# A change to a kernel

A Trainium2 kernel in raw Bass. Each change is traced through the code before it is run; then its result is given, and at the end why.

## The inputs

From the reference program:

~~~python
D_MODEL = 1024
BATCH = 1
SEQ = 512
DEPTH = 1
MEM_LEN = 256
HEAD_DIM = 64
A_HEADS = 8
A_KV_HEADS = 2
A_HALF_WIN = 128
B_HEADS = 8
B_BRANCHES = ((128, 1), (512, 4), (2048, 16))
MIX_WIDTH = (A_HEADS + B_HEADS) * HEAD_DIM
IN_SIZES = (A_HEADS * HEAD_DIM, A_KV_HEADS * HEAD_DIM, A_KV_HEADS * HEAD_DIM,
            B_HEADS * HEAD_DIM, B_HEADS * HEAD_DIM, B_HEADS * HEAD_DIM)
N_BUCKETS = 32
MAX_DISTANCE = 1024
X_HEADS = 4
X_HEAD_DIM = D_MODEL // X_HEADS
N_GROUPS = 4
EXPERTS_PER_GROUP = 8
TOP_K = 2
D_EXPERT = 512
ALPHA = (2.0 * DEPTH) ** 0.25
BETA = (8.0 * DEPTH) ** -0.25
LN_EPS = 1e-5
NEG = -1e30
kernel_name = "hybrid_dilated_window_moe_encoder"
~~~

The reference program's inputs, by name, type and shape:

~~~text
x: float32 [1, 512, 1024]
mem: float32 [1, 256, 1024]
ln_in_g: float32 [1024]
ln_in_b: float32 [1024]
w_in: float32 [1, 1024, 2304]
rel_bias: float32 [32, 16]
sink_a: float32 [1, 8]
norm_a_g: float32 [1, 512]
norm_b_g: float32 [1, 512]
w_out: float32 [1, 1024, 1024]
ln1_g: float32 [1, 1024]
ln1_b: float32 [1, 1024]
xq: float32 [1, 1024, 1024]
xkv: float32 [1, 1024, 2048]
xo: float32 [1, 1024, 1024]
ln2_g: float32 [1, 1024]
ln2_b: float32 [1, 1024]
w_group: float32 [1, 1024, 4]
b_group: float32 [1, 4]
w_router: float32 [1, 1024, 32]
b_router: float32 [1, 32]
w_gate: float32 [1, 4, 8, 1024, 512]
w_up: float32 [1, 4, 8, 1024, 512]
w_down: float32 [1, 4, 8, 512, 1024]
ln3_g: float32 [1, 1024]
ln3_b: float32 [1, 1024]
~~~

## The kernel

This version passes the check below. Parts that the changes do not touch are left out, as marked.

~~~python
from contextlib import ExitStack
import concourse.bass as bass
from concourse import mybir
F32 = mybir.dt.float32
F32R = mybir.dt.float32r
BF16 = mybir.dt.bfloat16
I32 = mybir.dt.int32
U32 = mybir.dt.uint32
ALU = mybir.AluOpType
ACT = mybir.ActivationFunctionType
AX = mybir.AxisListType.X
P = 128
# ... lines 13 to 15 left out
NT = SEQ // P
# ... lines 17 to 29 left out
UNIT = 4096
# ... lines 31 to 35 left out
PLAN = [("memT", 4, "BB", None), ("xk", 8, "AD", None), ("bias", 2, "DD", None), ("xv", 2, "AD", None),
        ("hT", 4, "BB", None), ("xv", 1, "A", None), ("hT", 4, "BB", None), ("xv", 1, "D", None), ("qa", 4, "AD", None), ("ka", 1, "A", None), ("va", 1, "D", None), ("qb", 4, "AD", None),
# ... lines 38 to 59 left out
PAIRS = [("A", j) for j in range(4)] + [("B", j) for j in range(4)]
def head_of(pair, hb):
    group, j = PAIRS[pair]
    return 2 * j + hb + (8 if group == "B" else 0)
def keys_of(pair, tile):
    if PAIRS[pair][0] == "B":
        return list(range(NT))
    return [k for k in (tile - 1, tile, tile + 1) if 0 <= k < NT]
def build(nc, x, mem, ln_in_g, ln_in_b, w_in, rel_bias, sink_a, norm_a_g, norm_b_g, w_out, ln1_g, ln1_b,
          xq, xkv, xo, ln2_g, ln2_b, w_group, b_group, w_router, b_router, w_gate, w_up, w_down,
          ln3_g, ln3_b, bucket_onehot, band_mask, out):
    y_dram = nc.dram_tensor("y_dram", (2 * SEQ, D), F32, kind="Internal").ap()
    bias_dram = nc.dram_tensor("bias_dram", (16, 1024), F32, kind="Internal").ap()
    wk = lambda w, a, b: w[0, :, a:b].rearrange("(k p) n -> p k n", p=P)
    slab_src = {"xk0": wk(xkv, 0, 512), "xk1": wk(xkv, 512, 1024), "xv0": wk(xkv, 1024, 1536),
                "xv1": wk(xkv, 1536, 2048), "qa": wk(w_in, 0, 512), "kava": wk(w_in, 512, 768),
                "qb": wk(w_in, 768, 1280), "kb": wk(w_in, 1280, 1792), "vb": wk(w_in, 1792, 2304),
                "wo0": wk(w_out, 0, 512), "wo1": wk(w_out, 512, 1024), "xq0": wk(xq, 0, 512),
                "xq1": wk(xq, 512, 1024), "xo0": wk(xo, 0, 512), "xo1": wk(xo, 512, 1024)}
    gate_src = w_gate.rearrange("a g e (k p) n -> (a g e) p k n", p=P)
    up_src = w_up.rearrange("a g e (k p) n -> (a g e) p k n", p=P)
    down_src = w_down.rearrange("a g e (k p) n -> (a g e) p k n", p=P)
    with ExitStack() as ctx:
        def sb(name, shape, dt=F32):
            return ctx.enter_context(nc.sbuf_tensor(name, shape, dt))
        def sem(name):
            return ctx.enter_context(nc.semaphore(name))
        PS = ctx.enter_context(nc.psum_tensor("PS", [P, 8, 512], F32))
        arena = -(-nc.sbuf_base // 32) * 32
        units = sb("units", [P, 6 * UNIT])
        R2 = sb("R2", [P, 4096])
        Q = sb("Q", [P, 9216])
        def parts(name, start, floats):
            return nc.alloc_sbuf_tensor_at(name, [P, floats], F32R, offset=arena + 4 * start, align_bytes=32)
        unit = lambda u: units[:, u * UNIT:(u + 1) * UNIT]
        slab = lambda s: unit(SLABS.index(s) % STAGES).rearrange("p (k n) -> p k n", k=KC)
        w_lo = parts("w_lo", 0, STAGES * UNIT)
        w_hi = parts("w_hi", STAGES * UNIT, 2 * UNIT)
        slab_lo = lambda i: w_lo[:, (i % STAGES) * UNIT:(i % STAGES + 1) * UNIT].rearrange("p (k n) -> p k n", k=KC)
        slab_hi = lambda i: w_hi[:, (i % 2) * UNIT:(i % 2 + 1) * UNIT].rearrange("p (k n) -> p k n", k=KC)
# ... lines 100 to 107 stand in the diff
        Y = R2[:, :].rearrange("p (t f) -> p t f", t=NT)
        comb = units[:, 0:8 * D].rearrange("p (t r f) -> p t r f", t=NT, r=2)
        in_q = lambda name, start, floats: parts(name, 6 * UNIT + 4096 + start, floats)[:, :].rearrange("p (k s) -> p k s", k=KC)
        memR = Q[:, 0:2048].rearrange("p (t f) -> p t f", t=MT)
        memT_hi = in_q("memT_hi", 2048, 2048)
        memT_lo = in_q("memT_lo", 4096, 2048)
        qaT = Q[:, 0:2048].rearrange("p (j s) -> p j s", j=4)
        va = Q[:, 2560:3072].rearrange("p (t f) -> p t f", t=NT)
        qbT = Q[:, 3072:5120].rearrange("p (j s) -> p j s", j=4)
        kbT = Q[:, 5120:7168].rearrange("p (j s) -> p j s", j=4)
        qkb = Q[:, 3072:7168].rearrange("p (j s) -> p j s", j=8)
        qkb_hi = slab_hi(0)
        qkb_lo = parts("qkb_lo", 6 * UNIT + 4096 + 3072, 4096)[:, :].rearrange("p (j s) -> p j s", j=8)
        vb = Q[:, 7168:9216].rearrange("p (t f) -> p t f", t=NT)
        yT_hi = in_q("yT_hi", 0, 4096)
        yT_lo = in_q("yT_lo", 4096, 4096)
        xqT = Q[:, 4096:8192].rearrange("p (k s) -> p k s", k=KC)
        XKV = sb("XKV", [P, 4096])
        xkT = XKV[:, 0:2048].rearrange("p (k s) -> p k s", k=KC)
        xv = XKV[:, 2048:4096].rearrange("p (t f) -> p t f", t=MT)
        lnG = sb("lnG", [P, D])
        kaT = lambda g: Q[:, 2048:2560] if g == 0 else lnG[:, 0:512]
# ... lines 130 to 135 stand in the diff
        xprob = lambda h: (XW[:, 0:1024] if h % 2 == 0 else lnG[:, :]).rearrange("p (t m) -> p t m", t=NT)
        xprobT = XW[:, 1024:3072].rearrange("p (b m s) -> p b m s", b=2, m=MT)
        ident = sb("ident", [P, P])
        relb = sb("relb", [32, 16])
        nsink = sb("nsink", [P, 8])
        gains = sb("gains", [P, KC])
        stats = sb("stats", [P, NT, 2, 6])
        meanvar = sb("meanvar", [P, NT, 2])
        rstd = sb("rstd", [P, NT])
        half_neg = sb("half_neg", [P, 8])
# ... lines 146 to 152 stand in the diff
        xrsum = sb("xrsum", [P, 16])
        xrinv = sb("xrinv", [P, 16])
        h2_part = lambda i: (XKV[:, 2048 * i:2048 * i + 2048] if i < 2 else Q[:, 7168:9216]).bitcast(BF16).rearrange(
            "p (t f) -> p t f", t=NT)
        rest = Q[:, 6144:7168]
        xg = lambda s: lnG[:, 0:512] if s else Q[:, 6656:7168]
        silu = lnB[:, :].rearrange("p (b f) -> p b f", b=2)
        yrow = lambda u: Q[:, 4608 + 1024 * u:5632 + 1024 * u]
        xgT = lambda u: Q[:, 1024 * u:1024 + 1024 * u].rearrange("p (k s) -> p k s", k=KC)
        hid = Q[:, 2048:2560]
        hidT = lambda u: Q[:, 2560 + 512 * u:3072 + 512 * u].rearrange("p (k s) -> p k s", k=FC)
        in_bf16 = lambda start: Q[:, start:start + 256].bitcast(BF16).rearrange("p (t s) -> p t s", t=NT)
        pick = lambda u: in_bf16(3584 + 256 * u)
        ranked = lambda u: in_bf16(4096 + 256 * u)
        gate_w = lambda u: unit(3 * u).rearrange("p (k n) -> p k n", k=KC)
        gate_w2 = R2[:, :].rearrange("p (k n) -> p k n", k=KC)
        up_w = lambda u: unit(3 * u + 1).rearrange("p (k n) -> p k n", k=KC)
        down_w = lambda u: unit(3 * u + 2).rearrange("p (k n) -> p k n", k=FC)
        posJ = XW[:, 0:NT * COLS].rearrange("p (t c) -> p t c", t=NT)
        rankJ = XW[:, 640:640 + NT * COLS].rearrange("p (t c) -> p t c", t=NT)
        lg = XW[:, 1280:1424].rearrange("p (t c) -> p t c", t=NT)
        gsel = XW[:, 1424:1440].rearrange("p (t c) -> p t c", t=NT)
        gexp = XW[:, 1440:1456].rearrange("p (t c) -> p t c", t=NT)
        es = XW[:, 1456:1584].rearrange("p (t c) -> p t c", t=NT)
        tmp = XW[:, 1584:1712].rearrange("p (t c) -> p t c", t=NT)
        first = XW[:, 1712:1840].rearrange("p (t c) -> p t c", t=NT)
        second = XW[:, 1840:1968].rearrange("p (t c) -> p t c", t=NT)
        small = XW[:, 1968:2016].rearrange("p (n t) -> p n t", t=NT)
        countJ = XW[0:1, 2048:2048 + COLS].bitcast(I32)
        n_pairs = XW[0:1, 2210:2211].bitcast(I32)
        lev = XW[0:1, 2212:2216]
        chosen = XW[:, 2240:2304].bitcast(BF16).rearrange("p (t c) -> p t c", t=NT)
        gatew = sb("gatew", [P, NT, 2])
        router_w = sb("router_w", [P, KC, NR])
        router_b = sb("router_b", [P, NR])
        iota_e = sb("iota_e", [P, NE])
        iota_s = sb("iota_s", [P, P], BF16)
        before = sb("before", [P, P], BF16)
        ones = sb("ones", [P, P], BF16)
        numbers = sb("numbers", [P, NT, 3], BF16)
        idxf = sb("idxf", [P, 5])
        sidx = sb("sidx", [P, 2], U32)
        sidx_next = sb("sidx_next", [P, 2])
# ... lines 196 to 211 left out
        s_done, l_done, e_done, t_done, pv_done = map(sem, ["s_done", "l_done", "e_done", "t_done", "pv_done"])
        qk_hi_ok, qk_lo_ok = map(sem, ["qk_hi_ok", "qk_lo_ok"])
        pt_act, pt_dve = map(sem, ["pt_act", "pt_dve"])
        pair_ok, pair_turned = map(sem, ["pair_ok", "pair_turned"])
        sinkd_ok, sinke_ok, y_ok = map(sem, ["sinkd_ok", "sinke_ok", "y_ok"])
        ssq_ok, rms_ok, yn_ok = map(sem, ["ssq_ok", "rms_ok", "yn_ok"])
# ... lines 218 to 242 left out
        def waits_evac(eng, job):
            eng.wait_ge(evac_act, evacs("A", job))
# ... lines 245 to 269 left out
        def _(sp):
# ... lines 271 to 294 left out
            sp.wait_ge(evac_dve, evacs("D", job_of("bias", 1)))
            sp.dma_start(bias_dram, biasrow).then_inc(bias_out, 16)
            sp.wait_ge(bias_out, 16)
            sp.dma_start(XW[:, :].rearrange("p (h w) -> p h w", h=8),
                         bass.AP(bias_dram.tensor, 1 + TZ0 - P, [[1, P], [1024, 8], [1, 3 * P]])).then_inc(toep_a_in, 16)
            sp.dma_start(nsink[:, :], sink_a.partition_broadcast(P)).then_inc(small_in, 16)
# ... lines 301 to 307 left out
            for q in range(8):
                if q >= 4:
                    sp.wait_ge(l_done, 8 * (4 + q // 2 - 1))
# ... lines 311 to 325 left out
            def load_pair(pair, expert):
                for u in range(2):
                    for s in range(2):
                        sp.wait_ge(gu_done[s], pair * 2 + (u - 1))
                    if not (isinstance(pair, int) and (pair, u) == (1, 0)):
                        sp.dma_start(gate_w(u), gate_src[bass.ds(expert + u, 1)].rearrange("a p k n -> p (a k) n")).then_inc(gate_in[u], 16)
                    sp.dma_start(up_w(u), up_src[bass.ds(expert + u, 1)].rearrange("a p k n -> p (a k) n")).then_inc(up_in[u], 16)
                    for s in range(2):
                        sp.wait_ge(down_done[s], pair * 2 + (u - 1))
# ... lines 335 to 361 left out
        def _(pool):
            chain = [0]
            def link(ins):
                chain[0] += 1
                ins.then_inc(pool_chain, 1)
                pool.wait_ge(pool_chain, chain[0])
            link(nc.gpsimd.memset(ident[:, :], 0.0))
            nc.gpsimd.affine_select(out=ident[:, :], in_=ident[:, :], compare_op=ALU.not_equal, fill=1.0, base=0,
# ... lines 370 to 376 left out
            link(nc.gpsimd.memset(ones[:, :], 1.0))
# ... lines 378 to 380 left out
            def layer_rstd(n):
                t = n % NT
                pool.wait_ge(var_ok, n + 1)
                link(nc.gpsimd.tensor_scalar(rstd[:, t:t + 1], meanvar[:, t, 1:2], EPS, None, ALU.add))
                nc.gpsimd.tensor_tensor(rstd[:, t:t + 1], rstd[:, t:t + 1], half_neg[:, 0:1], ALU.pow).then_inc(rstd_ok, 1)
            def split_lo(name, pieces=range(PIECES)):
                i = SLABS.index(name)
                for c in pieces:
                    pool.wait_ge(hi_ok, PIECES * i + c + 1)
                    nc.gpsimd.tensor_tensor(piece(slab_lo(i), name, c), piece(slab(name), name, c),
                                            piece(slab_hi(i), name, c).bitcast(F32), ALU.subtract).then_inc(lo_pool, 1)
# ... lines 392 to 394 left out
            for i in range(8):
                j = i // 2 + 4 * (i % 2)
                pool.wait_ge(qk_hi_ok, i + 1)
                nc.gpsimd.tensor_tensor(qkb_lo[:, j, :], qkb[:, j, :], qkb_hi[:, j, :].bitcast(F32),
                                        ALU.subtract).then_inc(qk_lo_ok, 1)
            for g in range(2):
                pool.wait_ge(ssq_ok, NT * (g + 1))
                part = slice(NT * g, NT * g + NT)
                link(nc.gpsimd.tensor_scalar(rms[:, part], ssq[:, part], 1.0 / 512, EPS, ALU.mult, ALU.add))
                nc.gpsimd.tensor_tensor(rms[:, part], rms[:, part], half_neg[:, part], ALU.pow).then_inc(rms_ok, 1)
            def h2_parts(t):
                pool.wait_ge(parts_act, 2 * t + 1)
                nc.gpsimd.tensor_tensor(rest, H[:, t, :], h2_part(0)[:, t, :], ALU.subtract).then_inc(rest_ok, 1)
                pool.wait_ge(rest_ok, t + 1)
                pool.wait_ge(parts_act, 2 * t + 2)
                nc.gpsimd.tensor_tensor(h2_part(2)[:, t, :], rest, h2_part(1)[:, t, :], ALU.subtract).then_inc(part_ok, 1)
# ... lines 411 to 446 left out
            def first_output(t):
                pool.wait_ge(weighed_ok, t - 1)
                nc.gpsimd.tensor_tensor(H[:, t, :], H[:, t, :], comb[:, t, 0, :], ALU.add).then_inc(comb_ok, 1)
            def shift(t):
                pool.wait_ge(scaled_ok, t + 1)
                nc.gpsimd.tensor_tensor(H[:, t, :], H[:, t, :], lnB[:, :], ALU.add).then_inc(shift_ok, 1)
# ... lines 453 to 463 left out
        def _(act):
# ... lines 465 to 471 left out
            def job_copy(job, dst, src, scale=1.0):
                act.wait_ge(job_done, job + 1)
                nc.scalar.activation(dst, src, ACT.Copy, scale=scale).then_inc(evac_act, 1)
            def my_jobs(name):
                return [i for i, job in enumerate(JOBS[name]) if EVAC[job] == "A"]
            def split_hi(name):
# ... lines 478 to 482 left out
                for c in range(PIECES):
                    if i == 0:
                        act.wait_ge(first_in[c], 16)
                    if name in ("wo0", "wo1"):
                        for k in range(2 * c, 2 * c + 2):
                            last = nc.scalar.activation(slab_hi(i)[:, k, :], slab(name)[:, k, :], ACT.Copy,
                                                        scale=gains[:, k:k + 1])
                    else:
                        last = nc.scalar.activation(piece(slab_hi(i), name, c), piece(slab(name), name, c), ACT.Copy)
                    last.then_inc(hi_ok, 1)
            def tile_hi(name, i, dst, backwards=False):
                job = job_of(name, i)
                act.wait_ge(job_done, job + 1)
                nc.scalar.activation(half_tile(dst, i, backwards), PS[:, BANK[job], :].rearrange("p (c s) -> p c s", c=4),
                                     ACT.Copy).then_inc(evac_act, 1)
# ... lines 498 to 503 left out
                    split_hi(("xk1", "xv0")[i // 4])
            split_hi("xv1")
            for i in my_jobs("xv"):
                job_copy(job_of("xv", i), xv[:, i % 2, 512 * (i // 2):512 * (i // 2) + 512], PS[:, BANK[job_of("xv", i)], :])
                for j in range(2 * i, 2 * i + 4):
                    tile_hi("hT", j, aT_hi)
                if i == 0:
                    split_hi("qa")
            for i in my_jobs("qa"):
                job_copy(job_of("qa", i), flipped(qaT[:, i, :]), tiles(PS[:, BANK[job_of("qa", i)], :]), -HD ** -0.5)
                if i == 0:
                    split_hi("kava")
            split_hi("qb")
            act.wait_ge(job_done, job_of("ka", 0) + 1)
            for g in range(2):
                for part in range(2):
                    last = nc.scalar.activation(kaT(g)[HD * part:HD * part + HD, :],
                                                PS[HD * g:HD * g + HD, BANK[job_of("ka", 0)], :], ACT.Copy)
            last.then_inc(evac_act, 1)
            for i in my_jobs("qb"):
                job_copy(job_of("qb", i), flipped(qbT[:, i, :]), tiles(PS[:, BANK[job_of("qb", i)], :]), -HD ** -0.5)
                if i == 0:
                    split_hi("kb")
            for i in my_jobs("kb"):
                job_copy(job_of("kb", i), kbT[:, i, :], PS[:, BANK[job_of("kb", i)], :])
                if i == 0:
                    split_hi("vb")
            act.wait_ge(gain_in, 32)
            for i in my_jobs("vb"):
                job_copy(job_of("vb", i), vb[:, i, :], PS[:, BANK[job_of("vb", i)], :])
# ... lines 534 to 572 stand in the diff
                        sum_squares(0, t)
            for i in range(4):
                tile_hi("yT", i, yT_hi, backwards=True)
            act.wait_ge(y_ok, 8)
            for t in range(NT):
                sum_squares(1, t)
            for i in range(4, 8):
                tile_hi("yT", i, yT_hi, backwards=True)
            split_hi("wo1")
            split_hi("xq0")
            for i in range(8):
                tile_hi("h1T", i, aT_hi)
            def q_copy(i):
                job_copy(job_of("xq", i), xqT[:, i, :], PS[:, BANK[job_of("xq", i)], :], -XD ** -0.5)
            q_copy(0)
            split_hi("xq1")
            q_copy(2)
            def o_copy(h):
                for c in range(2):
                    act.wait_ge(xpv_done, 2 * h + c + 1)
                    nc.scalar.activation(yT_hi[:, 2 * h + c, :], PS[:, 6 + c, :], ACT.Copy).then_inc(xo_act, 1)
            def exps(h):
                for u in (2 * h, 2 * h + 1):
                    act.wait_ge(xm_done, u + 1)
                    if h >= 2:
                        act.wait_ge(xt_done, h - 1)
                    for i in range(2):
                        nc.scalar.activation(xprob(h)[:, 2 * (u % 2) + i, :], PS[:, u % 4, 256 * i:256 * i + 256], ACT.Exp,
                                             bias=xnmax[:, 2 * u + i:2 * u + i + 1], scale=-1.0,
                                             accum_out=xrsum[:, 2 * u + i:2 * u + i + 1]).then_inc(xe_done, 1)
            def turned(h):
# ... lines 604 to 606 left out
                nc.scalar.activation(xprobT[:, h % 2, 0, :], PS[:, 4, :], ACT.Copy).then_inc(xpt_act, 1)
# ... lines 608 to 625 left out
            def h2_parts(t):
                act.wait_ge(h_ok, 2 * NT + t + 1)
                nc.scalar.activation(h2_part(0)[:, t, :], H[:, t, :], ACT.Copy).then_inc(parts_act, 1)
                act.wait_ge(rest_ok, t + 1)
                nc.scalar.activation(h2_part(1)[:, t, :], rest, ACT.Copy).then_inc(parts_act, 1)
# ... lines 631 to 639 left out
            nc.scalar.activation(gexp, gexp, ACT.Exp).then_inc(gexp_ok, 1)
            act.wait_ge(gexp_in, 2)
            nc.scalar.activation(small[:, 4, :], small[:, 4, :], ACT.Exp).then_inc(gexp_ok, 1)
            act.wait_ge(table_ok, 1)
            pairs = act.value_load(n_pairs, min_val=NE // 2, max_val=NE // 2 * LEVELS)
            def rows_of(s, count):
                act.wait_ge(rows_done[s], count)
                nc.scalar.activation(xg(s), PS[:, 2 + s, :], ACT.Copy).then_inc(rows_ok[s], 1)
            def xgt_of(u, s, count):
                act.wait_ge(xt2_done[s], count)
                dst = xgT(u).rearrange("p (b c) s -> p c b s", b=2)[:, :, :, HALF * s:HALF * s + HALF]
                nc.scalar.activation(dst, from_halves(s), ACT.Copy).then_inc(xgt_ok[s], 1)
# ... lines 652 to 660 left out
            def visits(p):
                for u in range(2):
# ... lines 663 to 667 left out
                    def y_left(s):
                        act.wait_ge(down_done[s], p * 2 + (u + 1))
                        nc.scalar.activation(yrow(u)[HALF * s:HALF * s + HALF, 0:512], PS[0:HALF, 5 + s, :],
                                             ACT.Copy).then_inc(ya_ok[s], 1)
# ... lines 672 to 697 left out
            for t in range(2):
                act.wait_ge(rstd_ok, 3 * NT + t + 1)
                act.wait_ge(gain_ok, t + 1)
                nc.scalar.activation(H[:, t, :], H[:, t, :], ACT.Copy, scale=rstd[:, t:t + 1]).then_inc(scaled_ok, 1)
                act.wait_ge(comb_in[0][t + 2], 16)
                nc.scalar.activation(comb[:, t + 2, 0, :], comb[:, t + 2, 0, :], ACT.Copy,
                                     scale=gatew[:, t + 2, 0:1]).then_inc(weighed_ok, 1)
        @block.vector
        def _(dve):
            chain = [0]
            def link(ins):
                chain[0] += 1
                ins.then_inc(dve_chain, 1)
                dve.wait_ge(dve_chain, chain[0])
            def my_jobs(name):
                return [i for i, job in enumerate(JOBS[name]) if EVAC[job] == "D"]
            def job_copy(job, dst, src, scale=1.0):
                dve.wait_ge(job_done, job + 1)
                if scale == 1.0:
                    nc.vector.tensor_copy(dst, src).then_inc(evac_dve, 1)
                else:
                    nc.vector.tensor_scalar(dst, src, scale, None, ALU.mult).then_inc(evac_dve, 1)
            def norm_stats(n):
# ... lines 721 to 725 left out
                link(last)
                nc.vector.bn_aggr(meanvar[:, t, :], stats[:, t, :, :].rearrange("p c s -> p (c s)")).then_inc(var_ok, 1)
            def norm_apply(n):
# ... lines 729 to 731 left out
                link(nc.vector.scalar_tensor_tensor(H[:, t, :], H[:, t, :], meanvar[:, t, 0:1], lnG[:, :],
                                                    ALU.subtract, ALU.mult))
                dve.wait_ge(rstd_ok, n + 1)
                nc.vector.scalar_tensor_tensor(H[:, t, :], H[:, t, :], rstd[:, t:t + 1], lnB[:, :],
                                               ALU.mult, ALU.add).then_inc(h_ok, 1)
            def split_lo(name):
                i = SLABS.index(name)
                for c in range(PIECES):
                    dve.wait_ge(hi_ok, PIECES * i + c + 1)
                    if name in ("wo0", "wo1"):
                        for k in range(2 * c, 2 * c + 2):
                            last = nc.vector.scalar_tensor_tensor(slab_lo(i)[:, k, :], slab(name)[:, k, :], gains[:, k:k + 1],
                                                                  slab_hi(i)[:, k, :].bitcast(F32), ALU.mult, ALU.subtract)
                    else:
                        last = nc.vector.tensor_tensor(piece(slab_lo(i), name, c), piece(slab(name), name, c),
                                                       piece(slab_hi(i), name, c).bitcast(F32), ALU.subtract)
                    last.then_inc(lo_dve, 1)
            def tile_lo(name, i, hi, lo, backwards=False):
                job = job_of(name, i)
                dve.wait_ge(job_done, job + 1)
                dve.wait_ge(evac_act, evacs("A", job))
                nc.vector.tensor_tensor(half_tile(lo, i, backwards), PS[:, BANK[job], :].rearrange("p (c s) -> p c s", c=4),
                                        half_tile(hi, i, backwards).bitcast(F32), ALU.subtract).then_inc(evac_dve, 1)
# ... lines 755 to 770 left out
            for i in range(2):
                job = job_of("bias", i)
                dve.wait_ge(job_done, job + 1)
                nc.vector.scalar_tensor_tensor(biasrow[:, 512 * i:512 * i + 512], PS[0:16, BANK[job], :], -1.0,
                                               maskrow[:, 512 * i:512 * i + 512], ALU.mult, ALU.add).then_inc(evac_dve, 1)
            norm_apply(2)
            norm_apply(3)
            for i in my_jobs("xv"):
                if i == 3:
                    for j in range(4, 8):
                        tile_lo("hT", j, aT_hi, aT_lo)
                job_copy(job_of("xv", i), xv[:, i % 2, 512 * (i // 2):512 * (i // 2) + 512], PS[:, BANK[job_of("xv", i)], :])
                if i == 1:
                    for j in range(4):
                        tile_lo("hT", j, aT_hi, aT_lo)
                    split_lo("qa")
            dve.wait_ge(small_in, 16)
            link(nc.vector.tensor_scalar(nsink[:, :], nsink[:, :], -1.0, None, ALU.mult))
            for i in my_jobs("qa"):
                job_copy(job_of("qa", i), flipped(qaT[:, i, :]), tiles(PS[:, BANK[job_of("qa", i)], :]), -HD ** -0.5)
                if i == 1:
                    split_lo("kava")
            split_lo("qb")
            job_copy(job_of("va", 0), va.rearrange("p t f -> p (t f)"), PS[:, BANK[job_of("va", 0)], :])
            for i in my_jobs("qb"):
                job_copy(job_of("qb", i), flipped(qbT[:, i, :]), tiles(PS[:, BANK[job_of("qb", i)], :]), -HD ** -0.5)
                if i == 1:
                    split_lo("kb")
            for i in my_jobs("kb"):
                job_copy(job_of("kb", i), kbT[:, i, :], PS[:, BANK[job_of("kb", i)], :])
                if i == 1:
                    split_lo("vb")
            for i in my_jobs("vb"):
# ... lines 804 to 829 stand in the diff
                        keys = keys_of(pair, tile)
                        w = P * len(keys)
                        x0 = TZ0 + P * (keys[0] - tile)
                        q = 2 * pair + hb
                        head = head_of(pair, hb)
                        if pair < 4:
                            dve.wait_ge(toep_a_in, 16)
                            bias = toep_a(head)[:, x0 - (TZ0 - P):x0 - (TZ0 - P) + w]
                        else:
# ... lines 839 to 860 stand in the diff
                                                ALU.mult).then_inc(yn_ok, 1)
            for i in range(4):
                tile_lo("yT", i, yT_hi, yT_lo, backwards=True)
            divide(7)
            dve.wait_ge(rms_ok, 2)
            for t in range(NT):
                nc.vector.tensor_scalar(Y[:, t, 512:1024], Y[:, t, 512:1024], rms[:, NT + t:NT + t + 1], None,
                                        ALU.mult).then_inc(yn_ok, 1)
            for i in range(4, 8):
                tile_lo("yT", i, yT_hi, yT_lo, backwards=True)
            split_lo("wo1")
            def residual(name, i):
                job, hf, t = job_of(name, i), i // 4, i % 4
                cols = slice(512 * hf, 512 * hf + 512)
                dve.wait_ge(job_done, job + 1)
                nc.vector.scalar_tensor_tensor(H[:, t, cols], H[:, t, cols], ALPHA, PS[:, BANK[job], :], ALU.mult,
                                               ALU.add).then_inc(evac_dve, 1)
            def norm(n):
                norm_stats(n)
                norm_apply(n)
            for i in range(4):
                residual("mix", i)
            for i in range(4, 7):
                residual("mix", i)
                if i < 6:
                    dve.wait_ge(evac_dve, evacs("D", job_of("mix", i)))
                    norm(NT + i - 4)
            for i in range(4):
                tile_lo("h1T", i, aT_hi, aT_lo)
# ... lines 890 to 901 left out
            def o_copy(h):
                for c in range(2):
                    dve.wait_ge(xo_act, 2 * h + c + 1)
                    nc.vector.tensor_tensor(aT_lo[:, 2 * h + c, :], PS[:, 6 + c, :], yT_hi[:, 2 * h + c, :].bitcast(F32),
                                            ALU.subtract).then_inc(xo_dve, 1)
# ... lines 907 to 911 left out
            def divided(h):
                for u in (2 * h, 2 * h + 1):
                    dve.wait_ge(xe_done, 2 * u + 2)
                    link(nc.vector.reciprocal(xrinv[:, 2 * u:2 * u + 2], xrsum[:, 2 * u:2 * u + 2]))
# ... lines 916 to 953 left out
            over = lambda ap, n: ap.unsqueeze(2).to_broadcast([P, NT, n])
# ... lines 955 to 958 left out
            link(tt(lg, PS[:, 4, 0:NT * NR].rearrange("p (t c) -> p t c", t=NT),
                    router_b[:, :].unsqueeze(1).to_broadcast([P, NT, NR]), ALU.add))
            gl, el = lg[:, :, 0:NG], lg[:, :, NG:NR]
            def first_of(dst, values, n, top, at):
                link(reduce(top, values, AX, ALU.max))
                link(tt(dst, values, over(top, n), ALU.is_equal))
                link(stt(dst, dst, -100.0, iota_e[:, 0:n].unsqueeze(1).to_broadcast([P, NT, n]), ALU.mult, ALU.add))
                link(reduce(at, dst, AX, ALU.min))
                link(tt(dst, dst, over(at, n), ALU.is_equal))
            first_of(gsel, gl, NG, small[:, 0, :], small[:, 1, :])
            tt(gexp, gl, over(small[:, 0, :], NG), ALU.subtract).then_inc(gexp_in, 1)
            link(ts(tmp[:, :, 0:NG], gsel, -1.0, BIG, ALU.add, ALU.mult))
            group = lambda ap: ap.unsqueeze(3).to_broadcast([P, NT, NG, EG])
            by_group = lambda ap: ap.rearrange("p t (g e) -> p t g e", g=NG)
            link(tt(by_group(es), by_group(el), group(gsel), ALU.mult))
            link(tt(by_group(es), by_group(es), group(tmp[:, :, 0:NG]), ALU.add))
            first_of(first, es, NE, small[:, 2, :], small[:, 1, :])
            link(stt(es, first, -3 * BIG, es, ALU.mult, ALU.add))
            first_of(second, es, NE, small[:, 3, :], small[:, 1, :])
            link(tt(chosen, first, second, ALU.add))
            nc.vector.engine_nop().then_inc(chosen_ok, 1)
            tt(small[:, 4, :], small[:, 3, :], small[:, 2, :], ALU.subtract).then_inc(gexp_in, 1)
            link(stt(tmp, second, 2.0, first, ALU.mult, ALU.add))
            dve.wait_ge(pos_done, 1)
            link(stt(es, PS[:, 5, 0:P].rearrange("p (t c) -> p t c", t=NT), 1.0, chosen, ALU.add, ALU.mult))
            link(ts(posJ[:, :, 0:NE], es, -1.0, None, ALU.add))
# ... lines 985 to 994 left out
            for level in range(LEVELS + 1):
                ts(countJ[:, NE * level:NE * level + NE], counts, -1.0 * P * level, 0.0, ALU.add, ALU.max)
            link(reduce(lev[:, 0:1], counts, AX, ALU.max))
            link(ts(lev[:, 1:2], lev[:, 0:1], 1.0 * P, 1.0, ALU.is_gt, ALU.add))
            for level in range(2, LEVELS):
                link(stt(lev[:, 1:2], lev[:, 0:1], 1.0 * P * level, lev[:, 1:2], ALU.is_gt, ALU.add))
            ts(n_pairs, lev[:, 1:2], NE / 2, None, ALU.mult).then_inc(table_ok, 1)
            for level in range(1, LEVELS + 1):
                ts(posJ[:, :, NE * level:NE * level + NE], es, -1.0 - P * level, None, ALU.add)
            link(nc.vector.tensor_copy(rankJ.rearrange("p t (l e) -> p t l e", e=NE),
                                       tmp.unsqueeze(2).to_broadcast([P, NT, LEVELS + 1, NE])))
# ... lines 1006 to 1008 left out
            def tokens_of_slots(u, wait_for):
                idx = PS[:, 7, 0:3]
                ts(idxf[:, 0:1], idx[:, 0:1], -0.5, 1.5, ALU.mult, ALU.add)
                ts(idxf[:, 2:3], idx[:, 0:1], 0.0, 1.0 * OOB, ALU.is_equal, ALU.mult)
                ts(idxf[:, 3:4], idx[:, 0:1], 1.0 * SEQ, -1.0 * SEQ, ALU.mult, ALU.add)
                wait_for(ts(idxf[:, 1:2], idx[:, 2:3], 1.0 * P, None, ALU.mult))
                wait_for(tt(idxf[:, 1:2], idxf[:, 1:2], idx[:, 1:2], ALU.add))
                wait_for(stt(idxf[:, 4:5], idxf[:, 1:2], idxf[:, 0:1], idxf[:, 2:3], ALU.mult, ALU.add))
                tt(sidx_next[:, u:u + 1], idxf[:, 4:5], idxf[:, 3:4], ALU.add).then_inc(idx_ok, 1)
            dve.wait_ge(idxmm_done, 1)
            tokens_of_slots(0, link)
            dve.wait_ge(gexp_ok, 2)
            link(reduce(small[:, 5, :], gexp, AX, ALU.add))
            link(nc.vector.reciprocal(small[:, 6, :], small[:, 5, :]))
            link(ts(small[:, 7, :], small[:, 4, :], 1.0, None, ALU.add))
            link(nc.vector.reciprocal(small[:, 8, :], small[:, 7, :]))
            link(tt(gatew[:, :, 0], small[:, 8, :], small[:, 6, :], ALU.mult))
# ... lines 1026 to 1071 left out
            for t in range(NT):
                if t < 2:
                    dve.wait_ge(alpha_ok, 1)
                    dve.wait_ge(comb_in[0][t], 16)
                    link(stt(H[:, t, :], comb[:, t, 0, :], gatew[:, t, 0:1], H[:, t, :], ALU.mult, ALU.add))
# ... lines 1077 to 1079 left out
                stt(H[:, t, :], comb[:, t, 1, :], gatew[:, t, 1:2], H[:, t, :], ALU.mult, ALU.add).then_inc(comb_used, 1)
                dve.wait_ge(comb_used, t + 1)
                norm_stats(3 * NT + t)
                if t < 2:
                    dve.wait_ge(var_ok, 3 * NT + t + 1)
                    dve.wait_ge(lng_in[3], 32)
                    stt(H[:, t, :], H[:, t, :], meanvar[:, t, 0:1], lnG[:, :], ALU.subtract, ALU.mult).then_inc(gain_ok, 1)
# ... lines 1087 to 1089 left out
        def _(pe):
            def free(job):
                before = [j for j in range(job) if BANK[j] == BANK[job]]
                if before and EVAC[before[-1]] == "A":
                    pe.wait_ge(evac_act, evacs("A", before[-1]))
                elif before:
                    pe.wait_ge(evac_dve, evacs("D", before[-1]))
            def transposes(job, src, width=4):
                for c in range(width):
                    last = nc.tensor.transpose(PS[:, BANK[job], P * c:P * c + P], src[:, P * c:P * c + P], ident[:, :])
# ... lines 1100 to 1138 left out
            for i in range(2):
                job = job_of("bias", i)
# ... lines 1141 to 1164 left out
                last = product(PS[:, BANK[job], P * t:P * t + P], act_columns(aT_hi, aT_lo, t), weight_rows("kava", slice(P, 2 * P)))
            last.then_inc(job_done, 1)
            for name in ("qb", "kb"):
                for i in range(4):
                    from_columns(job_of(name, i), name, i)
            for i in range(4):
                free(job_of("vb", i))
                product(PS[:, BANK[job_of("vb", i)], :], act_columns(aT_hi, aT_lo, i), weight_rows("vb"),
                        "vb" if i == 0 else None).then_inc(job_done, 1)
            waits_evac(pe, job_of("vb", 3))
            def scores(n):
                pair, tile, hb = n // 8, (n // 2) % 4, n % 2
                group, j = PAIRS[pair]
                keys = keys_of(pair, tile)
                rows = slice(HD * hb, HD * hb + HD)
                if n >= 4:
                    pe.wait_ge(l_done, n - 3)
                if group == "B":
                    if n % 8 == 0:
                        pe.wait_ge(qk_lo_ok, 2 * j + 2)
                    for i, (q_part, k_part) in enumerate(((qkb_hi, qkb_hi), (qkb_hi, qkb_lo), (qkb_lo, qkb_hi))):
                        last = nc.tensor.matmul(PS[:, n % 4, :], q_part[rows, j, P * tile:P * tile + P],
                                                k_part[rows, 4 + j, :], start=(i == 0), stop=(i == 2))
                    last.then_inc(s_done, 1)
                    return
                nc.tensor.matmul(PS[:, n % 4, 0:P * len(keys)], qaT[rows, j, P * tile:P * tile + P],
                                 kaT(j // 2)[rows, P * keys[0]:P * (keys[-1] + 1)], start=True, stop=True).then_inc(s_done, 1)
            def turn(n):
                keys = keys_of(n // 8, (n // 2) % 4)
                pe.wait_ge(e_done, n + 1)
# ... lines 1195 to 1201 stand in the diff
                group, j = PAIRS[pair]
                keys = keys_of(pair, tile)
                pe.wait_ge(pt_act, r + 1)
                pe.wait_ge(pt_dve, r + 1)
                if tile == 0 and pair >= 2:
                    pe.wait_ge(y_ok, pair - 1)
                for c, key in enumerate(keys):
                    for hb in range(2):
# ... lines 1210 to 1216 stand in the diff
                pe.wait_ge(pair_ok, pair + 1)
# ... lines 1218 to 1233 stand in the diff
                if i >= 4:
                    pe.wait_ge(y_ok, 8)
                free(job_of("yT", i))
                transposes(job_of("yT", i), Y[:, i % 4, 512 * (i // 4):512 * (i // 4) + 512])
            def transpose_h(name, i, norm):
                pe.wait_ge(h_ok, NT * norm + i // 2 + 1)
                free(job_of(name, i))
                transposes(job_of(name, i), H[:, i // 2, 512 * (i % 2):512 * (i % 2) + 512])
            def dense_out(name, i, slab_name, hi, lo, chunks=(0, KC)):
                job = job_of(name, i)
                if chunks[0] == 0:
                    free(job)
                last = product(PS[:, BANK[job], :], act_columns(hi, lo, i % 4), weight_rows(slab_name), slab_name, chunks)
                if chunks[1] == KC:
                    last.then_inc(job_done, 1)
            for i in range(4):
                transpose_y(i)
            turn_pair(7)
            waits_evac(pe, job_of("yT", 3))
            for i in range(4):
                dense_out("mix", i, "wo0", yT_hi, yT_lo, (0, 4))
                if i == 2:
                    for j in range(4, 8):
                        transpose_y(j)
            waits_evac(pe, job_of("yT", 7))
            for i in range(4):
                dense_out("mix", i, "wo0", yT_hi, yT_lo, (4, KC))
            for i in range(4, 7):
                dense_out("mix", i, "wo1", yT_hi, yT_lo)
# ... lines 1263 to 1301 left out
            def turn_x(h):
# ... lines 1303 to 1306 left out
                for mt in range(MT):
                    for i in range(NT):
                        last = nc.tensor.transpose(PS[:, 4 + mt, P * i:P * i + P],
                                                   xprob(h)[:, i, P * mt:P * mt + P], ident[:, :])
# ... lines 1311 to 1376 left out
            def turn_rows(s, count):
                pe.wait_ge(rows_ok[s], count)
                for c in range(4):
                    last = nc.tensor.transpose(PS[:, 2 + s, P * c:P * c + P], xg(s)[:, P * c:P * c + P], ident[:, :])
# ... lines 1381 to 1396 left out
            def visits(p):
                for u in range(2):
# ... lines 1399 to 1441 left out
                    for c in range(FC):
                        last = nc.tensor.transpose(PS[:, 4, P * c:P * c + P], hid[:, P * c:P * c + P], ident[:, :])
# ... lines 1444 to 1491 left out
~~~

## The check

Each version is built for the chip and then run in the instruction-level simulator with its race detector on. The run must end, and the outputs must be finite and agree with the reference within bounds. A version can fail by a data race, a semaphore race, a deadlock, NaN or inf, wrong values, a read of memory that it has not written, or a refusal by the build. The simulator fills memory that was never written with NaN and refuses most reads of bytes that still belong to an earlier tile. The race detector takes semaphore waits and drains, with what follows from them, as order. Queue order serves between TensorE's matmuls and transposes, except in the row-tile case below; on another engine it does not order a compute instruction's write after an earlier compute instruction's read, whatever the distance. It also counts as data races, when nothing orders them, two engines on one PSUM bank and 32-partition quadrant, reads included; two matmuls from different row tiles of one tiling mode into one bank and quadrant; and two Pool instructions in which different Q7 cores both read or both write the same 16 partitions, the cores being counted from each operand's start partition. A wait on an engine's compute instruction covers its earlier compute instructions. Most reads of SBUF or PSUM bytes last written under another tensor's name are refused, padding included.

## Change 1, to the kernel above

~~~diff
--- before.py
+++ after.py
@@ -100,8 +100,6 @@
         aT_lo = parts("aT_lo", 5 * UNIT, UNIT)[:, :].rearrange("p (k s) -> p k s", k=KC)
         toep_b = lambda s: units[:, 5 * UNIT + s * TZW:5 * UNIT + (s + 1) * TZW]
         pairT = units[:, 5 * UNIT + 4 * TZW:6 * UNIT]
-        prob = lambda s: units[:, 2 * UNIT + 512 * s:2 * UNIT + 512 * (s + 1)]
-        probT = lambda s: units[:, 2 * UNIT + 2048 + 512 * s:2 * UNIT + 2048 + 512 * (s + 1)]
         H = sb("H", [P, NT, D])
         aT_hi = parts("aT_hi", 6 * UNIT, 4096)[:, :].rearrange("p (k s) -> p k s", k=KC)
         h2T = R2[:, :].rearrange("p (k s) -> p k s", k=KC)
@@ -130,6 +128,11 @@
         lnB = sb("lnB", [P, D])
         XW = sb("XW", [P, 3072])
         toep_a = lambda s: XW[:, s * 3 * P:(s + 1) * 3 * P]
+        def prob(n):
+            return units[:, 2 * UNIT + 384 * (n % 6):2 * UNIT + 384 * (n % 6 + 1)] if n < 32 else XW[:, 512 * (n % 6):512 * (n % 6 + 1)]
+        def probT(n):
+            start = 2 * UNIT + (2304 + 448 * (n % 4) if n < 32 else 2048 + 512 * (n % 4))
+            return units[:, start:start + (384 if n < 32 else 512)]
         onehot = XW[0:32, 0:1024]
         maskrow = XW[0:16, 1024:2048]
         biasrow = XW[0:16, 2048:3072]
@@ -146,7 +149,7 @@
         nmax = sb("nmax", [P, 64])
         rsum = sb("rsum", [P, 64])
         rinv = sb("rinv", [P, 64])
-        sinkx = sb("sinkx", [P, 8])
+        sinkx = sb("sinkx", [P, 2, 8])
         ssq = sb("ssq", [P, 8])
         rms = sb("rms", [P, 8])
         xnmax = sb("xnmax", [P, 16])
@@ -534,39 +537,40 @@
                 if i == 0:
                     split_hi("wo0")
             def sum_squares(g, t):
-                nc.scalar.activation(XW[:, 0:512], Y[:, t, 512 * g:512 * g + 512], ACT.Square,
+                nc.scalar.activation(units[:, 2 * UNIT:2 * UNIT + 512], Y[:, t, 512 * g:512 * g + 512], ACT.Square,
                                      accum_out=ssq[:, NT * g + t:NT * g + t + 1]).then_inc(ssq_ok, 1)
                 act.wait_ge(ssq_ok, NT * g + t + 1)
-            for m in range(34):
+            for m in range(35):
                 if m < 32:
                     for n in (2 * m, 2 * m + 1):
                         w = P * len(keys_of(n // 8, (n // 2) % 4))
                         act.wait_ge(l_done, n + 1)
-                        nc.scalar.activation(prob(n % 4)[:, 0:w], prob(n % 4)[:, 0:w], ACT.Exp, bias=nmax[:, n:n + 1],
+                        nc.scalar.activation(prob(n)[:, 0:w], prob(n)[:, 0:w], ACT.Exp, bias=nmax[:, n:n + 1],
                                              scale=-1.0, accum_out=rsum[:, n:n + 1]).then_inc(e_done, 1)
-                if 1 <= m <= 32:
-                    n = 2 * (m - 1)
+                if 2 <= m <= 33:
+                    n = 2 * (m - 2)
                     w = P * len(keys_of(n // 8, (n // 2) % 4))
                     act.wait_ge(t_done, n + 1)
                     if n >= 4:
                         act.wait_ge(pv_done, n // 2 - 1)
-                    nc.scalar.activation(probT(n % 4)[:, 0:w], PS[:, 4 + n % 2, 0:w], ACT.Copy).then_inc(pt_act, 1)
-                if m >= 5 and (m - 2) % 4 == 3 and PAIRS[(m - 2) // 4][0] == "A":
-                    act.wait_ge(sinkd_ok, (m - 2) // 4 + 1)
-                    nc.scalar.activation(sinkx[:, :], sinkx[:, :], ACT.Exp).then_inc(sinke_ok, 1)
+                    nc.scalar.activation(probT(n)[:, 0:w], PS[:, 4 + n % 2, 0:w], ACT.Copy).then_inc(pt_act, 1)
+                if m >= 4 and m % 4 == 0 and m // 4 <= 4:
+                    pair = m // 4 - 1
+                    act.wait_ge(sinkd_ok, pair + 1)
+                    nc.scalar.activation(sinkx[:, pair % 2, :], sinkx[:, pair % 2, :], ACT.Exp).then_inc(sinke_ok, 1)
                 if 1 <= m <= 8:
                     if m == 1:
                         act.wait_ge(evac_dve, evacs("D", job_of("vb", 3)))
                         act.wait_ge(s_done, 1)
                     j = (m - 1) // 2 + 4 * ((m - 1) % 2)
                     nc.scalar.activation(qkb_hi[:, j, :], qkb[:, j, :], ACT.Copy).then_inc(qk_hi_ok, 1)
-                if m % 4 == 1 and m >= 5:
+                if m % 4 == 2 and m >= 6:
                     pair = m // 4 - 1
                     act.wait_ge(pv_done, 4 * pair + 4)
                     if pair:
                         act.wait_ge(pair_turned, pair)
                     nc.scalar.activation(pairT, PS[:, 6 + pair % 2, :], ACT.Copy).then_inc(pair_ok, 1)
-                if m == 19:
+                if m == 20:
                     act.wait_ge(y_ok, 4)
                     load_norm(1, ln1_g, ln1_b)
                     for t in range(NT):
@@ -804,26 +808,26 @@
                 job_copy(job_of("vb", i), vb[:, i, :], PS[:, BANK[job_of("vb", i)], :])
                 if i == 1:
                     split_lo("wo0")
+            def sink_logits(pair):
+                sk = nsink[:, 2 * pair:2 * pair + 2].unsqueeze(1).to_broadcast([P, NT, 2])
+                dve.wait_ge(l_done, 8 * pair + 8)
+                nc.vector.tensor_tensor(sinkx[:, pair % 2, :].rearrange("p (i b) -> p i b", b=2),
+                                        nmax[:, 8 * pair:8 * pair + 8].rearrange("p (i b) -> p i b", b=2), sk,
+                                        ALU.subtract).then_inc(sinkd_ok, 1)
             def divide(pair):
                 group, j = PAIRS[pair]
                 part = slice(8 * pair, 8 * pair + 8)
                 dve.wait_ge(e_done, 8 * pair + 8)
                 if group == "A":
-                    sk = nsink[:, 2 * j:2 * j + 2].unsqueeze(1).to_broadcast([P, NT, 2])
-                    if pair:
-                        dve.wait_ge(sinke_ok, pair)
-                    nc.vector.tensor_tensor(sinkx[:, :].rearrange("p (i b) -> p i b", b=2),
-                                            nmax[:, part].rearrange("p (i b) -> p i b", b=2), sk,
-                                            ALU.subtract).then_inc(sinkd_ok, 1)
                     dve.wait_ge(sinke_ok, pair + 1)
-                    link(nc.vector.tensor_tensor(rsum[:, part], rsum[:, part], sinkx[:, :], ALU.add))
+                    link(nc.vector.tensor_tensor(rsum[:, part], rsum[:, part], sinkx[:, pair % 2, :], ALU.add))
                 dst = Y[:, :, P * pair:P * pair + P].rearrange("p t (b d) -> p t b d", b=2)
                 link(nc.vector.reciprocal(rinv[:, part], rsum[:, part]))
                 dve.wait_ge(pair_turned, pair + 1)
                 inv = rinv[:, part].rearrange("p (i b) -> p i b", b=2).unsqueeze(3).to_broadcast([P, NT, 2, HD])
                 nc.vector.tensor_tensor(dst, PS[:, 6 + pair % 2, :].rearrange("p (i b d) -> p i b d", b=2, d=HD),
                                         inv, ALU.mult).then_inc(y_ok, 1)
-            for m in range(34):
+            for m in range(35):
                 if m < 32:
                     for n in (2 * m, 2 * m + 1):
                         pair, tile, hb = n // 8, (n // 2) % 4, n % 2
@@ -839,22 +843,24 @@
                             dve.wait_ge(toep_b_in[q % 4], 16 * (q // 4 - 1))
                             bias = toep_b(q % 4)[:, x0:x0 + w]
                         dve.wait_ge(s_done, n + 1)
-                        if n >= 4:
-                            dve.wait_ge(t_done, n - 3)
+                        if n >= 6:
+                            dve.wait_ge(t_done, n - 5)
                         nc.vector.tensor_tensor_reduce(
-                            out=prob(n % 4)[:, 0:w], in0=PS[:, n % 4, 0:w], in1=bias, scale=1.0,
+                            out=prob(n)[:, 0:w], in0=PS[:, n % 4, 0:w], in1=bias, scale=1.0,
                             scalar=nsink[:, head:head + 1] if head < 8 else 3e38, op0=ALU.add, op1=ALU.min,
                             accum_out=nmax[:, n:n + 1]).then_inc(l_done, 1)
-                if 1 <= m <= 32:
-                    n = 2 * (m - 1) + 1
+                if 2 <= m <= 33:
+                    n = 2 * (m - 2) + 1
                     w = P * len(keys_of(n // 8, (n // 2) % 4))
                     dve.wait_ge(t_done, n + 1)
                     if n >= 4:
                         dve.wait_ge(pv_done, n // 2 - 1)
-                    nc.vector.tensor_copy(probT(n % 4)[:, 0:w], PS[:, 4 + n % 2, 0:w]).then_inc(pt_dve, 1)
-                if m >= 6 and m % 4 == 2:
+                    nc.vector.tensor_copy(probT(n)[:, 0:w], PS[:, 4 + n % 2, 0:w]).then_inc(pt_dve, 1)
+                if m < 16 and m % 4 == 3:
+                    sink_logits(m // 4)
+                if m >= 7 and m % 4 == 3:
                     divide(m // 4 - 1)
-                if m == 22:
+                if m == 23:
                     dve.wait_ge(rms_ok, 1)
                     for t in range(NT):
                         nc.vector.tensor_scalar(Y[:, t, 0:512], Y[:, t, 0:512], rms[:, t:t + 1], None,
@@ -1195,7 +1201,7 @@
                 if n >= 2:
                     pe.wait_ge(pt_act if n % 2 == 0 else pt_dve, n // 2)
                 for c in range(len(keys)):
-                    last = nc.tensor.transpose(PS[:, 4 + n % 2, P * c:P * c + P], prob(n % 4)[:, P * c:P * c + P], ident[:, :])
+                    last = nc.tensor.transpose(PS[:, 4 + n % 2, P * c:P * c + P], prob(n)[:, P * c:P * c + P], ident[:, :])
                 last.then_inc(t_done, 1)
             def values(r):
                 pair, tile = r // 4, r % 4
@@ -1210,7 +1216,7 @@
                         rows = slice(HD * hb, HD * hb + HD)
                         v = va[:, key, HD * (j // 2):HD * (j // 2) + HD] if group == "A" else vb[:, key, P * j + HD * hb:P * j + HD * hb + HD]
                         last = nc.tensor.matmul(PS[rows, 6 + pair % 2, P * tile:P * tile + P], v,
-                                                probT((2 * r + hb) % 4)[:, P * c:P * c + P],
+                                                probT(2 * r + hb)[:, P * c:P * c + P],
                                                 start=(c == 0), stop=(c == len(keys) - 1))
                 last.then_inc(pv_done, 1)
             def turn_pair(pair):
@@ -1218,16 +1224,16 @@
                 for t in range(NT):
                     last = nc.tensor.transpose(PS[:, 6 + pair % 2, P * t:P * t + P], pairT[:, P * t:P * t + P], ident[:, :])
                 last.then_inc(pair_turned, 1)
-            for m in range(34):
+            for m in range(35):
                 if m < 32:
                     scores(2 * m)
                     scores(2 * m + 1)
-                if 1 <= m <= 32:
-                    turn(2 * m - 2)
-                    turn(2 * m - 1)
                 if 2 <= m <= 33:
-                    values(m - 2)
-                if m % 4 == 2 and m >= 6:
+                    turn(2 * m - 4)
+                    turn(2 * m - 3)
+                if m >= 3:
+                    values(m - 3)
+                if m % 4 == 3 and m >= 7:
                     turn_pair(m // 4 - 1)
             def transpose_y(i):
                 pe.wait_ge(yn_ok, i + 1)
~~~

### Trace

1. Hunks in order.
- The old `prob` and `probT` lambdas (four 512-wide slots each in unit 2) go.
- New `prob(n)`: n < 32 uses six 384-wide slots in unit 2; n >= 32 uses six 512-wide slots in `XW`. New `probT(n)` sits at offset 2304+448*(n%4) or 2048+512*(n%4) of unit 2.
- `sinkx` becomes [P, 2, 8].
- ACT: 35 trips, the square's junk output moves from `XW` to unit 2 columns 0..511, the copy lags by two, sink exp runs at m=4,8,12,16, pairT at m%4==2, norm work at m=20.
- DVE: `sink_logits` is split out of `divide`, the prob slot wait becomes `t_done, n - 5`, the copy lags by two, divide runs at m%4==3, rms scaling at m=23.
- PE: `prob(n)` and `probT(2 * r + hb)` operands, turn lags by two, values by three, turn_pair at m%4==3.

2. Sizes. Group A has at most three keys, w=384. Slots: 6*384=2304; the last probT ends at 2304+1344+384=4032, inside 4096. Group B: 6*512=3072, all of XW; the last probT ends at 2048+2048=4096. `sinkx` grows by 32 bytes a partition. Prob is written and read under one tensor name on each side of n=32, and probT always under `units`. Every index fits.

3. Does reuse of a prob slot wait for its reader? n=6 waits t_done 1, which is turn(0). n=38 (slot 2) waits t_done 33, which is turn(32). n=63 waits t_done 58, which is turn(57). Turn waits e_done, so the exp is behind it as well. The six-slot distance matches `t_done, n - 5`.

4. Does prob in XW overrun a toep_a still being read? DVE queue order does not serve for write after read, so a semaphore path is needed. `scores(n)` waits `l_done, n - 3`, and DVE waits `s_done, n + 1`; hence writer n has l_done n-3 behind it, covering reads through n-4.
- n=32 writes 1024..1535, heads 2 and 3, last read at n=15.
- n=33 writes 1536..2047, heads 4 and 5, last read at n=23.
- n=34 writes 2048..2559, heads 5 and 6; head 6 is last read at n=30, and l_done 31 covers it.
- n=35 writes 2560..3071, heads 6 and 7; head 7 is last read at n=31, and l_done 32 covers it exactly.
The handover is tight but ordered.

5. probT across n=32. probT(32) is 2048..2559, over prob(29) (slot 5, 1920..2303) and probT(28) (2304..2687). ACT waits t_done 33 and pv_done 15, covering turn(29) and values(14). probT(33), 2560..3071, meets probT(28) and probT(29); pv_done 15 again. probT(34) and probT(35) meet 29, 30 and 31; pv_done 16 covers values(15). Both engines' old writes precede these through pt_act and pt_dve in values.

6. Can the stagger lock? PE trip m: scores need l_done 2m-2 (DVE trip m-1); turn needs e_done 2m-2 (ACT trip m-2) and pt count m-2 (copy trips through m-1); values(m-3) needs pt m-2 (trips m-1). ACT and DVE trip m need t_done 2m-3 or 2m-2 from PE trip m, and pv_done m-3 from PE trip m-1. At m=2: t_done 1, no pv wait. At m=33: copy n=62. At m=34: values(31). No cycle.

7. Pair work. ACT m=6 waits pv_done 4, given by PE m=6; PE m=7 runs turn_pair(0); DVE m=7 runs divide(0). PE m=11 runs values(8), needing y_ok 1 from DVE m=7. At m=34 ACT copies pairT for pair 7, and PE's `turn_pair(7)` after the loop serves `divide(7)`. The norm step at ACT m=20 wants y_ok 4, from divide(3) at DVE m=19; rms at DVE m=23 follows ssq from ACT m=20. The counts close.

8. Sink. sink_logits(0) at m=3 waits l_done 8, already issued by DVE; ACT m=4 waits sinkd_ok 1; divide(0) at m=7 waits sinke_ok 1. Slot 0 is rewritten by sink_logits(2) at m=11, after divide(0) linked its add and waited for the exp. Slot 1 follows likewise at m=15 after divide(1) at m=11. The values match the old formula, since j equals pair for group A.

9. Square junk, g=0. `units[:, 2 * UNIT:2 * UNIT + 512]` covers A slots 0 and 1, last used by n=30 and 31. At m=20 ACT has waited t_done 37, past turn(31); B's probT begins at 2048. The four squares are chained by ssq_ok. Clean.

10. Square junk, g=1. It runs after the loop, behind `act.wait_ge(y_ok, 8)`. Who else owns unit 2 then? `slab = unit(SLABS.index(s) % STAGES)`. w_hi is two units at STAGES*UNIT and aT_lo begins at 5*UNIT, pointing to STAGES=3. The order of the splits and slab_src gives vb index 8, wo0 9, wo1 10, xq0 11. So xq0 goes to 11 % 3 = unit 2, the unit whose first 512 columns these four squares overwrite.

11. When may the xq0 load land? Its wait is in left-out SP lines, and no SP line changes. In the passing code the last user of unit 2 was the probT read in values(31), so pv_done 32 sufficed. The squares now write after y_ok 8, and y_ok 8 comes later: pairT copy, turn_pair(7), then divide(7). A load released by the old last user would run beside the squares, or before them and lose columns of xq0. Only a wait on ssq_ok or something after it, such as yn_ok 8 or a mix job, would order the load. No printed line gives that order.

12. Does a printed line order it from the other side? ACT waits for the slab only in `split_hi("xq0")`, after the squares; nothing before `sum_squares(1, t)` waits on its arrival. That also leaves the squares free to follow the load. The old XW target had no such rival, so this hazard is new.

13. XW afterwards: xprob is written after xm_done, which DVE raises after every turn. That closes.

14. Weighing. Slots, handover, sink and stagger are ordered; the tightest is n=35, closed by `pe.wait_ge(l_done, n - 3)`. The open place is `sum_squares(1, t)` in unit 2 against the xq0 DMA, whose wait is unseen but needed only the end of values before this change. The forecast is a data race there, with a pass possible if the hidden wait lies later.

Verdict before the run: it fails with a data race (chance of passing: 42 in 100).

### Result

The version failed with a data race.

~~~text
RaceCondition: Single-core race (core 0)
WRITE(units) without proper synchronization with prior op WRITE(units) that updates slab_in2 to 64, but this WRITE only waited on slab_in2 >= 48. The prior op is SDMA packets on HWDGE queue of SP (qSPDynamicHW) engines 0,1,2,3,4,5,6,7,8,9,10,11,12,13,14,15 (#35 on engine 0).
Prior Instruction I-113 :  SP DMACopy wait:S[pv_done]>=32 out=[dt.float32@units_set+8192:[[24576, 128], [512, 8], [1, 512]]] in=[dt.float32@in_xq_set:[[1024, 128], [131072, 8], [1, 512]]] queue=qSPDynamicHW mode=Copy oob_is_err=True cce_op=AluOpType.bypass single_packet=False ant_dge_precooked=True  update:S[slab_in2]+=16
Current Instruction I-974 : ACT Activation wait:S[y_ok]>=8 out=[dt.float32@units_set+8192:[[24576, 128], [1, 512]], dt.float32@ssq_set+4:[[8, 128], [1, 1]]] in=[dt.float32@R2_set+512:[[4096, 128], [1, 512]], 0, 1, 0] func=ActivationFunctionType.Square  update:S[ssq_ok]++1
~~~

## Trying a fix

Steps 10 to 12 found this. I-113 is the xq0 load, released at `pv_done` 32 and raising `slab_in2` to 64; I-974, with `ssq_set+4`, is the g=1, t=0 square. ACT has seen only 48. The g=1 junk needs another home.

~~~diff
--- before.py
+++ after.py
@@ -538,5 +538,6 @@
                     split_hi("wo0")
             def sum_squares(g, t):
-                nc.scalar.activation(units[:, 2 * UNIT:2 * UNIT + 512], Y[:, t, 512 * g:512 * g + 512], ACT.Square,
+                junk = XW[:, 0:512] if g else units[:, 2 * UNIT:2 * UNIT + 512]
+                nc.scalar.activation(junk, Y[:, t, 512 * g:512 * g + 512], ACT.Square,
                                      accum_out=ssq[:, NT * g + t:NT * g + t + 1]).then_inc(ssq_ok, 1)
                 act.wait_ge(ssq_ok, NT * g + t + 1)
~~~

The g=1 squares return to `XW[:, 0:512]`, prob slot 0, last used by n=60; ACT's copy waited for `t_done` 61. Later `xprob` use follows as before the change. The g=0 squares stay in unit 2, before the pt_act counts behind `pv_done` 32, because XW then holds live probabilities. The remaining risk is a later fault that the stop hid, likely small since the loop had nearly run out. Chance of passing: 89 in 100.

The patched version passed the check.

The pass confirms that the g=1 squares no longer write the bytes that the load writes, though the two may still overlap in time, and that XW is free for them; the patched version was not run on a chip. It cures the fault and gives up half of the junk move. The forecast's "XW then holds live probabilities" is loose for slot 0: n=36 is turned by then, but n=42's write waits only `t_done` 37. The loop had not "nearly" but wholly run out at the stop: I-974 waits for `y_ok` 8, which `divide(7)` raises after the loop.

## Why change 1 failed

A load and an engine instruction that touch the same bytes, at least one of them writing, need an order that follows from semaphore waits or drains. The check supplies that rule. Before the change the squares' junk went to `XW[:, 0:512]`, which no load of a slab shares.

On a chip the fault would do harm too: the Trainium skill's "Trainium Architecture — The Big Picture" has engines synchronize only through semaphores, and a load that lands before the squares loses the first 512 columns of `xq0`'s unit.

The trace in hindsight. Steps 10 to 12 decided it. The message confirms the early release that step 11 inferred for the left-out SP lines, and the three stages of step 10. Step 12's claim on where ACT waits for the slab also rested on left-out lines; the message agrees with it.

Step 6 has a false clause: "scores need l_done 2m-2 (DVE trip m-1)". The last of those increments is n = 2m-3, in DVE trip m-2; the absence of a cycle stands.

Step 13, and with it the try's sentence on later `xprob` use, leaned on the left-out `xm_done` increments; the pass of the patched version supports it. The slot, handover, stagger and sink closings also stand in that version.

To carry over. When scratch output moves into a buffer that is also a ring slot for DMA loads, find which load next takes that slot and whether its release wait covers the new last writer, for each call site of the helper separately.
